# A change to a kernel

A Trainium2 kernel in raw Bass. Each change is traced through the code before it is run; then its result is given, and at the end why.

## The inputs

From the reference program:

~~~python
D_MODEL = 1024
BATCH = 1
SEQ = 1024
DEPTH = 1
DEC_BATCH = 8
DEC_SEQ = 4
PAST_LEN = 1024
PAGE_SIZE = 128
SWA_HEADS = 8
SWA_KV_HEADS = 2
SWA_HEAD_DIM = 64
SWA_GROUP = SWA_HEADS // SWA_KV_HEADS
SWA_WIDTH = SWA_HEADS * SWA_HEAD_DIM
KV_WIDTH = SWA_KV_HEADS * SWA_HEAD_DIM
WINDOW = 128
SWA_SCALE = SWA_HEAD_DIM ** -0.5
CHUNK = 128
CHUNK_GROUPS = 4
CHUNK_GROUP_DIM = 128
CHUNK_WIDTH = CHUNK_GROUPS * CHUNK_GROUP_DIM
MEM_LEN = 256
MEM_HEADS = 4
MEM_HEAD_DIM = 128
MEM_WIDTH = MEM_HEADS * MEM_HEAD_DIM
MEM_SCALE = MEM_HEAD_DIM ** -0.5
N_BRANCH = 3
BRANCH_WIDTH = 512
IN_WIDTH = SWA_WIDTH + 2 * KV_WIDTH + 2 * CHUNK_WIDTH + MEM_WIDTH + N_BRANCH * D_MODEL
PEER_HEADS = 8
PEER_N_KEYS = 128
PEER_N_EXPERTS = PEER_N_KEYS * PEER_N_KEYS
PEER_QUERY_DIM = 256
PEER_HALF = PEER_QUERY_DIM // 2
PEER_TOPK = 16
PEER_BLOCK = 128
EPS = 1e-6
NEG = -1e30
kernel_name = 'gated_chunkmlp_swa_mem_peer_step'
~~~

The reference program's inputs, by name, type and shape:

~~~text
x_prompt: float32 [1, 1024, 1024]
x_sample: float32 [8, 4, 1024]
cache_swa_k: float32 [1, 8, 128, 2, 64]
cache_swa_v: float32 [1, 8, 128, 2, 64]
cache_mem_k: float32 [1, 8, 256, 4, 128]
cache_mem_v: float32 [1, 8, 256, 4, 128]
mem_prompt: float32 [1, 256, 1024]
norm1_g: float32 [1, 1024]
w_in: float32 [1, 1024, 5376]
b_gate: float32 [1, 3, 1024]
swa_sinks: float32 [1, 8]
chunk_norm_g: float32 [1, 512]
chunk_ws: float32 [1, 4, 128, 128]
chunk_bs: float32 [1, 4, 128]
mem_norm_g: float32 [1, 1024]
w_mem_kv: float32 [1, 1024, 1024]
w_branch_out: float32 [1, 3, 512, 1024]
w_out: float32 [1, 1024, 1024]
norm2_g: float32 [1, 1024]
peer_wq: float32 [1, 1024, 2048]
peer_subkeys: float32 [1, 2, 128, 128]
peer_u: float32 [1, 16384, 1024]
peer_v: float32 [1, 16384, 1024]
final_norm_g: float32 [1024]
~~~

## The kernel

This version passes the check below. Parts that the changes do not touch are left out, as marked.

~~~python
from contextlib import ExitStack
import numpy as np
import concourse.bass as bass
from concourse import mybir
F32, U32, BF16 = mybir.dt.float32, mybir.dt.uint32, mybir.dt.bfloat16
ALU = mybir.AluOpType
ACT = mybir.ActivationFunctionType
AX = mybir.AxisListType
P = 128
D = 1024
DC = D // P
PROMPT = 1024
B, T = 8, 4
SAMPLE = B * T
# ... lines 15 to 19 left out
KV = 2
GQ = 4
HEADS = KV * GQ
# ... lines 23 to 25 left out
CG = 4
CW = CG * P
# ... lines 28 to 31 left out
MEM_SCALE = P ** -0.5
NBR = 3
# ... lines 34 to 36 left out
PH = 8
K = 16
NK = 128
EXPERTS = NK * NK
PAIRS = PH // 2
# ... lines 42 to 47 left out
NB = 4
# ... lines 49 to 53 left out
GROUP_TILES = ((0,), (1, 2), (3, 4, 5), (6, 7, 8))
NG = len(GROUP_TILES)
WIDEST = 3 * P
WSLOT = DC * 512
FBANKS = 5
def group_of(t):
    return next(g for g, tiles in enumerate(GROUP_TILES) if t in tiles)
def width(t):
    return SAMPLE if t == PTILES else P
def local(t):
    return P * (t - GROUP_TILES[group_of(t)][0])
def tokens(g):
    return sum(width(t) for t in GROUP_TILES[g])
# ... lines 67 to 83 left out
def front_units(g):
    tiles = GROUP_TILES[g]
# ... lines 86 to 109 left out
    if PTILES in tiles:
# ... lines 111 to 113 left out
        out += [("smp_probs", 0), ("smp_mem_turn", 0), ("smp_mem_soft", 0), ("smp_mix", 0), ("smp_mem_probs", 0)]
# ... lines 115 to 117 left out
    out += [("load_hb", t) for t in tiles]
    out += [("out", t, half) for half in range(2) for t in tiles]
    out += [("square_h", t) for t in tiles]
    out += [("norm_h", t) for t in tiles]
    out += [("turn_h", t) for t in tiles]
    if PTILES in tiles:
        out += [("pack_root", 0)]
# ... lines 125 to 140 stand in the diff
    W = tokens(u[1]) if kind in ("block", "gate", "query") else P
    column = 1.75e-3
    if kind in ("block", "query"):
        return DC * W * column
    if kind == "gate":
        return (DC + BC) * W * column
    if kind in ("chunk", "out", "mem_k", "mem_v"):
        return DC * 512 * column
    return dict(square=0.5, scale=0.5, turn=2.5, values=2.0, chunk_norm=0.5, spatial=2.0, mem_turn=1.0, scores=6.0, exps=1.0,
                divide=2.0, probs=6.0, mix=5.5, keep_k=0.2, knat=0.5, smp_scores=10.0, smp_turn=1.0, smp_soft=1.0, smp_probs=1.5,
                smp_mix=10.0, smp_mem=2.0, smp_mem_turn=1.0, smp_mem_soft=1.0, smp_mem_probs=1.0, smp_mem_mix=2.0, smp_mem_out=0.5,
                square_h=0.5, norm_h=2.0, turn_h=2.0, keys=1.5).get(kind, 0.1)
def waits_a_step(u):
    kind, n = u[0], u[1:]
# ... lines 155 to 158 left out
    if kind == "block" and n[1] in (0, WK + 1):
        return [("turn", feed(GROUP_TILES[n[0]][-1]))]
    if kind == "scores":
        return [("block", group_of(n[0]), WK)]
    if kind == "gate" and n[1] == 0:
        g = n[0]
        last = max(t for t in GROUP_TILES[g] if t < PTILES)
        return [[("mix", last)] + [("smp_mix", 0)] * (g == NG - 1), [("spatial", GROUP_TILES[g][-1])],
                [("mix", last)] + [("smp_mem_out", 0)] * (g == NG - 1)][n[2]]
    if kind == "out":
# ... lines 169 to 180 stand in the diff
    if kind == "smp_mem_turn":
        return [("smp_mem", B - 1)]
    if kind == "smp_mem_mix":
        return [("smp_mem_probs", 0)]
    return [(before, *n)] if before else []
def spread_out(units, steps):
    share = sum(cost(u) for u in units) / steps
# ... lines 188 to 204 left out
def build_steps():
    steps = []
    units = with_first_keys(0)
    at = units.index(("experts", 0, 0)) + 1
    steps += [(None, [u]) for u in units[:at]]
    left = units[at:]
    for g, tiles in enumerate(GROUP_TILES):
        batches = sum(SMP_BATCHES if t == PTILES else BATCHES for t in tiles)
        spread = spread_out(with_first_keys(g + 1), batches - 3) + [[]] * 3 if g + 1 < NG else [[]] * batches
        for t in tiles:
            mine = SMP_BATCHES if t == PTILES else BATCHES
            units = [[] for _ in range(mine)]
            if t == tiles[0]:
                units[0] += left
# ... lines 219 to 228 stand in the diff
                    units[late + k * room // len(ks)].append(u)
            for b in range(mine):
                steps.append((BATCHES * t + b, units[b] + spread.pop(0)))
    steps.append((TOTAL, []))
    return steps
STEPS = build_steps()
UNITS = [u for _, us in STEPS for u in us]
assert len(UNITS) == len(set(UNITS))
def spots(u):
    kind, n = u[0], u[1:]
# ... lines 239 to 250 left out
    if kind in ("smp_mem", "smp_mem_mix"):
# ... lines 252 to 254 left out
    if kind == "turn_h":
        return [("nturn", n[0], h) for h in range(2)]
    if kind in ("block", "values", "chunk", "spatial", "mem_k", "mem_v", "mem_turn", "out", "query"):
        return [u]
    if kind in ("knat", "smp_turn", "smp_mix", "smp_mem_turn", "smp_mem_probs"):
        return [(kind,)]
    return []
def halves(t):
    return (0, 1) if t else (1,)
# ... lines 264 to 269 stand in the diff
        end = tiles[-1]
        out += [(("vc", g), ("chunk", end)), (("u", g), ("block", g, WK + CG))]
        if g == 0:
            out += [(("mem", 0), ("mem_k", 1)), (("mem", 1), ("mem_v", 1))]
        out += [(("q", g), ("block", g, 3)), (("mq", g), ("block", g, 7)), (("kv", g), ("values", end))]
        out += [(("d", g, k), ("gate", g, *divmod(2 * k + (k > 0), NBR))) for k in range(DC * NBR // 2)]
        out += [(("o", g, h), ("out", end, h)) for h in range(2)]
        out += [(("wq", g, r), ("query", g, 4 * r + 3)) for r in range(4)]
    return out
LOADS = weight_loads()
# ... lines 280 to 287 stand in the diff
        XBUF[feed(_t)] = _k
FEEDS = len(XBUF)
def x_before(n):
    same = [m for m in range(n + 1) if XBUF[m] == XBUF[n]]
    return same[-2] if len(same) > 1 else None, len(same)
def offset(n):
    return n * P if n <= MT else local(n - MT)
def rows_of(n):
    return SAMPLE if n == feed(PTILES) else P
# ... lines 297 to 300 left out
class Steps:
    def __init__(self, eng, sem):
        self.eng, self.sem, self.n, self.last = eng, sem, 0, None
    def add(self, ins, signal=None, value=None):
        if signal is None:
            self.n += 1
            signal, value = self.sem, self.n
        self.last = (signal, value)
        return ins.then_inc(signal, 1)
# ... lines 310 to 312 left out
def build(nc, t):
    ctx = ExitStack()
    with ctx:
        def sem(name):
            return ctx.enter_context(nc.semaphore(name))
        ps = ctx.enter_context(nc.psum_tensor("ps", [P, 8, 512], F32))
        def keep(name, *shape, dt=F32):
            whole = (slice(None),) * (1 + len(shape))
            return ctx.enter_context(nc.sbuf_tensor(f"{name}_sb", [P, *shape], dt))[whole]
        ident, idents, iota16 = keep("ident", P), keep("idents", SAMPLE), keep("iota16", K)
        norm1_col, mem_norm_col = keep("norm1_col", DC), keep("mem_norm_col", DC)
        chunk_g, chunk_b = keep("chunk_g", CW), keep("chunk_b", CG, P)
        ws_T, ws_T_smp = keep("ws_T", CG, P), keep("ws_T_smp", CG, SAMPLE)
        gate_b, sinks, smp_sinks = keep("gate_b", DC * NBR), keep("sinks", HEADS), keep("smp_sinks", KV)
        bias = keep("bias", 2 * P)
        norm2_g, final_g, subT = keep("norm2_g", D), keep("final_g", D), keep("subT", 2, NK)
        u_ring, v_ring = keep("u_ring", 2, NB, D), keep("v_ring", 2, NB, D)
        h_buf, n2_cur, diag = keep("h_buf", 2, D), keep("n2_cur", D), keep("diag", 2, NB, P)
        w_ring = keep("w_ring", 2, WSLOT)
# ... lines 332 to 337 left out
        qT = keep("qT", 4, P)
# ... lines 339 to 359 left out
        def at(first, *shape, dt=F32):
            n = int(np.prod(shape)) // (2 if dt == BF16 else 1)
            assert first + n <= 6144
            a = area[:, first:first + n]
            if dt != F32:
                a = a.bitcast(dt)
            if len(shape) == 1:
                return a
            names = "abcd"[:len(shape)]
            return a.rearrange(f"p ({' '.join(names)}) -> p {' '.join(names)}", **{names[k]: shape[k] for k in range(1, len(shape))})
# ... lines 370 to 376 left out
        msc = at(4096, MH, MEM)
        mscT = at(5120, MH, MT, P)
        kcT, cv = at(0, B, P), at(1024, B, KVW)
        cache = at(2048, 2, MH * MEM)
        smp_sT, smp_snT = at(4096, KV, P), at(4352, KV, P)
        smp_s = at(4608, KV, P + SAMPLE)
        smp_pT, smp_pnT = at(4928, KV, P), at(5184, KV, P)
        smp_bias = at(5440, KV, P + SAMPLE)
        knat = at(5760, 2, KVW)
        smp_mT, smp_m, smp_mpT = at(0, MT, P), at(256, MEM), at(512, MT, P)
        merged = at(0, DC, WIDEST)
# ... lines 388 to 394 stand in the diff
        def bank(*name):
            return ps[:, 2 + SPOT[name] % FBANKS, :]
        def free(*name):
            return bank_out[SPOT[name] % FBANKS], SPOT[name] // FBANKS
        def gone(*name):
            return bank_out[SPOT[name] % FBANKS], SPOT[name] // FBANKS + 1
# ... lines 401 to 409 stand in the diff
            "m_ready", "mm_ready", "e_ready", "p_ready", "mp_ready", "kept"))
        smp_in, smp_m_ready, smp_e_ready, smp_p_ready = sem("smp_in"), sem("smp_m_ready"), sem("smp_e_ready"), sem("smp_p_ready")
        cache_in = [sem(f"cache_in{n}") for n in range(2)]
        cache_done = sem("cache_done")
        smp_mm_ready, smp_me_ready, smp_mp_ready = sem("smp_mm_ready"), sem("smp_me_ready"), sem("smp_mp_ready")
        sums_ready = sem("sums_ready")
# ... lines 416 to 422 stand in the diff
        h_in = [sem(f"h_in{n}") for n in range(2)]
        u_in = [[sem(f"u_in{n}{j}") for j in range(NB)] for n in range(2)]
        v_in = [[sem(f"v_in{n}{j}") for j in range(NB)] for n in range(2)]
        dots, gelus, c4_ready, diags, v_mm, v_added = (sem(n) for n in (
            "dots", "gelus", "c4_ready", "diags", "v_mm", "v_added"))
# ... lines 428 to 436 stand in the diff
            return a.unsqueeze(a.ndim).broadcast_to([a.shape[0], *shape])
        def h_count(x):
            return 16 * (x // 2 + (GROUPS if x == PTILES else 1))
# ... lines 440 to 450 stand in the diff
        @block.sync
        def _(sp):
# ... lines 453 to 459 stand in the diff
                    send(w_part(what, 0, 4, DC * P), t["w_b"][b:b + 4].rearrange("n p c m -> p n (c m)"), here)
                elif kind == "kv":
                    send(w_part(what, 0, DC, P), t["w_b"][WK], here)
                    send(w_part(what, DC * P, DC, P), t["w_vvc"][:, :, 0:KVW], here)
                elif kind == "vc":
                    send(w_part(what, 0, DC, CW), t["w_vvc"][:, :, KVW:KVW + CW], here)
                elif kind == "mem":
                    send(w_part(what, 0, DC, MW), t["w_mem"][:, :, k * MW:(k + 1) * MW], here)
                elif kind == "d":
                    send(w_part(what, 0, 2, (DC + BC) * P), t["w_d"][2 * k:2 * k + 2].rearrange("n p c m -> p n (c m)"), here)
                elif kind == "o":
                    send(w_part(what, 0, DC, 512), t["w_out"][:, :, 512 * k:512 * k + 512], here)
                else:
                    send(w_part(what, 0, DC, 512), t["w_q"][:, :, 512 * k:512 * k + 512], here)
            def load_x(x):
                n, g = feed(x), group_of(x)
                before, _ = x_before(n)
# ... lines 477 to 484 stand in the diff
                before, _ = x_before(n)
                if before is not None:
                    sp.wait_ge(f_mm, upto("turn", before, 1))
                send(x_buf[:, XBUF[n], :], t["mem"][m * P:(m + 1) * P, :], x_in[XBUF[n]])
            def values(x):
                if x == PTILES - 1:
                    sp.wait_ge(*gone("values", x))
                    send(t["v_prompt"], v_nat[:, x % 4, :], stored)
                elif x == PTILES:
                    sp.wait_ge(*gone("values", x))
                    send(t["v_sample_new"], v_nat[0:SAMPLE, x % 4, :], stored)
            def chunk_norm(x):
                if x == PTILES:
                    sp.wait_ge(c_ready, x + 1)
                    send(t["vc_out"], vc[0:SAMPLE, local(x) // P, :], vc_stored)
            def mem_k(m):
                sp.wait_ge(*gone("mem_k", m))
                send(t["mk_out"][m * P:(m + 1) * P, :], mk_nat[:, m, :], mem_stored)
            def mem_v(m):
                sp.wait_ge(*gone("mem_v", m))
# ... lines 505 to 508 left out
            def smp_load(_):
                sp.wait_ge(f_mm, upto("mmix", PTILES - 1))
# ... lines 511 to 515 left out
            def make_knat(_):
                sp.wait_ge(*gone("knat"))
                send(t["k_prompt"], knat[:, 0, :], stored)
                send(t["k_sample_new"], knat[0:SAMPLE, 1, :], stored)
            def smp_mem(b):
                if b < B - 1:
                    sp.wait_ge(cache_done, b + 1)
                else:
                    sp.wait_ge(f_mm, upto("smp_mem"))
                load_cache(b + 2)
            def smp_mem_mix(b):
                if B + b + 2 < 2 * B:
                    sp.wait_ge(cache_done, B - 1 + b + 1)
                    load_cache(B + b + 2)
            def load_hb(x):
                g = group_of(x)
                sp.wait_ge(f_mm, upto("proj", g, DC - 1, NBR - 1))
                k = local(x) // P
                send(h_new[0:width(x), k, :], t["x"][x * P:x * P + width(x), :], hb_in[k])
            def square_h(x):
                sp.wait_ge(*gone("out", x, 1))
# ... lines 537 to 554 stand in the diff
                for q in range(1, GROUPS):
                    send(root_h[q * SAMPLE:(q + 1) * SAMPLE, PTILES:TILES], root_h[0:SAMPLE, PTILES:TILES], packed)
            def pack(p):
                sp.wait_ge(chosen, PAIRS * PTILES + p + 1)
                part = slice(p * SAMPLE, (p + 1) * SAMPLE)
                send(i_packed[part, :], i_all[0:SAMPLE, PTILES % 2, part], packed)
                send(g_packed[part, :], g_all[0:SAMPLE, PTILES % 2, part], packed)
            def load_h(x):
                k = local(x) // P
                sp.wait_ge(h_stored[k], 16 * sum(k < len(GROUP_TILES[m]) for m in range(group_of(x) + 1)))
                if x >= 2:
                    sp.wait_ge(y_stored[x % 2], 16 * (x // 2))
                for q in range(GROUPS if x == PTILES else 1):
                    send(h_buf[q * SAMPLE:q * SAMPLE + width(x), x % 2, :], t["y"][x * P:x * P + width(x), :], h_in[x % 2])
            def store_y(x):
                sp.wait_ge(y_ready, x + 1)
                send(t["y"][x * P:x * P + width(x), :], h_buf[0:width(x), x % 2, :], y_stored[x % 2])
            def expert(n):
                if n == TOTAL:
# ... lines 574 to 584 stand in the diff
            for n, units in STEPS:
                if n is not None:
                    expert(n)
                for u in units:
# ... lines 589 to 601 stand in the diff
            sp.wait_ge(mem_stored, 16 * MT)
            sp.wait_ge(vc_stored, 16)
            sp.wait_ge(stored, 16 * (6 + MT))
            sp.wait_ge(y_stored[0], 16 * 5)
            sp.wait_ge(y_stored[1], 16 * 4)
        @block.tensor
# ... lines 608 to 614 stand in the diff
                for h in range(2):
                    pe.wait_ge(*free("turn", n, h))
                    for c in range(4):
                        at_c = (4 * h + c) * P
                        last = tr(bank("turn", n, h)[:, c * P:c * P + R], x_buf[0:R, XBUF[n], at_c:at_c + P], ident[0:R, 0:R])
                    last.then_inc(f_mm, 1)
            def project(g, n):
                W = tokens(g)
# ... lines 623 to 629 left out
                if n == 0:
                    pe.wait_ge(*gone("turn", feed(GROUP_TILES[g][-1]), 1))
# ... lines 632 to 642 left out
            def chunk(x):
                R, W, g = width(x), slice(local(x), local(x) + width(x)), group_of(x)
                wait_w(("vc", g))
                pe.wait_ge(*gone("turn", feed(x), 1))
# ... lines 647 to 661 left out
            def mem_k(m):
                wait_w(("mem", 0))
                if m == 0:
                    pe.wait_ge(*gone("turn", MT, 1))
# ... lines 666 to 679 left out
            def mem_turn(m):
                pe.wait_ge(*gone("mem_k", m))
# ... lines 682 to 685 left out
            def scores(x):
                g, W = group_of(x), slice(local(x), local(x) + P)
                keys = slice(0 if x else P, 2 * P)
                if x == GROUP_TILES[g][0]:
                    pe.wait_ge(*gone("block", g, FU - 1))
                    pe.wait_ge(*gone("block", g, WK))
                    if g:
                        pe.wait_ge(kept, g)
                    else:
                        pe.wait_ge(*gone("mem_turn", MT - 1))
# ... lines 696 to 726 left out
            def mix(x):
                pe.wait_ge(*free("mix", x))
                pe.wait_ge(*gone("values", x))
                for kv in range(KV):
                    part = slice(kv * HD, (kv + 1) * HD)
                    for half in halves(x):
                        pe.wait_ge(*gone("probs", x, kv, half))
# ... lines 734 to 737 left out
                for k in range(2):
                    pe.wait_ge(*gone("mprobs", x, k))
# ... lines 740 to 745 left out
            def make_knat(_):
                pe.wait_ge(*free("knat"))
                tr(bank("knat")[:, 0:KVW], k_T[:, P + local(PTILES - 1):P + local(PTILES - 1) + P], ident[:, :])
                tr(bank("knat")[0:SAMPLE, KVW:2 * KVW], k_T[:, P + S8.start:P + S8.stop], ident[:, :]).then_inc(f_mm, 1)
            def smp_scores(_):
                pe.wait_ge(smp_in, 16 * 3)
                for kv in range(KV):
                    part = slice(kv * HD, (kv + 1) * HD)
                    pe.wait_ge(*free("smp_scores", kv, 0))
# ... lines 755 to 758 left out
                    pe.wait_ge(*free("smp_scores", kv, 1))
# ... lines 760 to 764 left out
            def smp_turn(_):
                pe.wait_ge(*free("smp_turn"))
                for kv in range(KV):
                    pe.wait_ge(*gone("smp_scores", kv, 0))
                    pe.wait_ge(*gone("smp_scores", kv, 1))
# ... lines 770 to 774 left out
            def smp_probs(_):
                pe.wait_ge(smp_p_ready, 1)
                pe.wait_ge(*free("smp_probs", 0))
# ... lines 778 to 780 left out
                pe.wait_ge(*free("smp_probs", 1))
# ... lines 782 to 784 left out
            def smp_mix(_):
                pe.wait_ge(*free("smp_mix"))
                pe.wait_ge(*gone("smp_probs", 0))
                pe.wait_ge(*gone("smp_probs", 1))
# ... lines 789 to 807 left out
            def smp_mem_turn(_):
                pe.wait_ge(*gone("smp_mem"))
# ... lines 810 to 819 left out
            def smp_mem_mix(b):
                n = B + b
                pe.wait_ge(cache_in[n % 2], 16 * (n // 2 + 1))
                if b == 0:
                    pe.wait_ge(*gone("smp_mem_probs"))
# ... lines 825 to 832 left out
            def gate(g, i, j):
# ... lines 834 to 836 left out
                if i == 0 and j == 0:
                    pe.wait_ge(*gone("mix", max(x for x in GROUP_TILES[g] if x < PTILES)))
                    if g == NG - 1:
                        pe.wait_ge(*gone("smp_mix"))
                elif i == 0 and j == 1:
                    pe.wait_ge(u_ready, GROUP_TILES[g][-1] + 1)
                elif i == 0:
                    pe.wait_ge(*gone("mmix", max(x for x in GROUP_TILES[g] if x < PTILES)))
                    if g == NG - 1:
                        pe.wait_ge(*gone("smp_mem_mix"))
# ... lines 847 to 864 left out
            def turn_h(x):
# ... lines 866 to 873 left out
            def query(g, n):
                W = tokens(g)
                wait_w(("wq", g, n // 4))
                w = w_part(("wq", g, n // 4), 0, DC, 512)
                if n == 0:
                    pe.wait_ge(*gone("nturn", GROUP_TILES[g][-1], 1))
                pe.wait_ge(*free("query", g, n))
                for c in range(DC):
                    last = mm(bank("query", g, n)[:, 0:W], w[:, c, n % 4 * P:(n % 4 + 1) * P], xnT[:, c, 0:W],
                              start=c == 0, stop=c == DC - 1)
                last.then_inc(f_mm, 1)
            def keys(x, p):
# ... lines 886 to 896 stand in the diff
                    return
                n -= 1
                x, M = tile_of(n), width(tile_of(n))
                mine = [j for j in range(NB) if j not in on_vector(n)]
                for j in mine:
# ... lines 902 to 904 left out
                        pe.wait_ge(sum_taken, x)
                    pe.wait_ge(v_in[n % 2][j], 16 * (n // 2 + 1))
                    pe.wait_ge(diags, TENSOR_ROWS[NB * n + j + 1])
                    for half in range(2):
# ... lines 909 to 915 stand in the diff
                      smp_mem_probs=smp_mem_probs, smp_mem_mix=smp_mem_mix, gate=gate, out=out, turn_h=turn_h,
                      query=query, keys=keys)
            for n, units in STEPS:
                for u in units:
                    if u[0] in DO:
                        DO[u[0]](*u[1:])
                if n is not None:
                    expert(n)
        @block.scalar
        def _(act):
            fn = nc.scalar.activation
# ... lines 927 to 935 left out
            def project(g, n):
# ... lines 937 to 939 left out
                if n == 0 and g:
                    for k in range(3):
                        act.wait_ge(h_stored[k], 16 * sum(k < len(GROUP_TILES[m]) for m in range(g)))
                    act.wait_ge(n2_ready, GROUP_TILES[g - 1][-1] + 1)
# ... lines 944 to 953 left out
            def values(x):
                R = width(x)
                act.wait_ge(f_mm, upto("values", x))
                if x >= 4:
                    act.wait_ge(f_mm, upto("mix", x - 3))
# ... lines 959 to 973 left out
            def exps(x):
                keys = slice(0 if x else P, 2 * P)
# ... lines 976 to 982 left out
                if x == GROUP_TILES[group_of(x)][0]:
                    act.wait_ge(f_mm, upto("spatial", GROUP_TILES[group_of(x)][-1]))
# ... lines 985 to 989 left out
                for h in range(MH):
                    A.add(fn(msc[:, h, :], bank("mscores", x, h // 2)[:, h % 2 * MEM:(h % 2 + 1) * MEM], ACT.Exp,
                             bias=row[:, 5, h:h + 1], scale=MEM_SCALE, accum_out=row[:, 6, h:h + 1]),
                          *(left("mscores", x, h // 2) if h % 2 else ()))
            def probs(x):
                if x:
                    act.wait_ge(f_mm, upto("mix", x - 1))
# ... lines 997 to 1000 left out
            def mix(x):
# ... lines 1002 to 1013 left out
            def smp_scores(_):
                for kv in range(KV):
                    act.wait_ge(f_mm, upto("smp_scores", kv, 0))
                    A.add(fn(smp_sT[:, kv, :], bank("smp_scores", kv, 0)[:, 0:P], ACT.Copy), *left("smp_scores", kv, 0))
                    act.wait_ge(f_mm, upto("smp_scores", kv, 1))
                    A.add(fn(smp_snT[0:SAMPLE, kv, :], bank("smp_scores", kv, 1)[0:SAMPLE, 0:P], ACT.Copy), *left("smp_scores", kv, 1))
            def smp_soft(_):
# ... lines 1021 to 1024 left out
            def smp_probs(_):
                act.wait_ge(f_mm, upto("smp_probs", 0))
                A.add(fn(smp_pT.rearrange("p a n -> p (a n)"), bank("smp_probs", 0)[:, 0:KV * P], ACT.Copy), *left("smp_probs", 0))
                act.wait_ge(f_mm, upto("smp_probs", 1))
# ... lines 1029 to 1041 left out
            def gate(g, i, j):
                k, W = NBR * i + j, tokens(g)
                act.wait_ge(f_mm, upto("gate", g, i, j))
                if k >= 2:
                    act.wait_ge(*gone("proj", g, *divmod(k - 2, NBR)))
                if g == 0 and k == 0:
                    act.wait_ge(halved, 1)
                A.add(fn(sig[:, k % 2, 0:W], bank("gate", g, i, j)[:, 0:W], ACT.Tanh, bias=gate_b[:, k:k + 1], scale=0.5),
                      *left("gate", g, i, j))
            def square_h(x):
                R, k = width(x), local(x) // P
                act.wait_ge(*gone("out", x, 1))
                act.wait_ge(*gone("out", x, 0))
                A.settle()
                A.add(fn(dump_h[0:R, :], h_new[0:R, k, :], ACT.Square, scale=D ** -0.5, accum_out=mean_h[0:R, x:x + 1]))
                A.settle()
                A.add(fn(root_h[0:R, x:x + 1], mean_h[0:R, x:x + 1], ACT.Sqrt, bias=eps[0:R, :]), h_squared, x + 1)
            def turn_h(x):
                R, W = width(x), slice(local(x), local(x) + width(x))
                for h in range(2):
                    act.wait_ge(f_mm, upto("nturn", x, h))
# ... lines 1063 to 1073 stand in the diff
                A.add(fn(raised[0:R].rearrange("p h k -> p (h k)"), shifted[0:R].rearrange("p h k -> p (h k)"), ACT.Exp),
                      raised_ready, g + 1)
            def make_diag(n):
                if n:
                    x, M = tile_of(n - 1), width(tile_of(n - 1))
# ... lines 1079 to 1081 left out
                    for j in range(NB):
                        if j not in on_vector(n - 1):
                            A.add(fn(diag[:, (n - 1) % 2, j, 0:M], (ident if M == P else idents)[:, :], ACT.Copy,
# ... lines 1085 to 1096 left out
            DO = dict(square=square, block=project, values=values, chunk=chunk, mem_k=mem_k, mem_v=mem_v, exps=exps,
                      probs=probs, mix=mix, keep_k=keep_k, knat=make_knat, smp_scores=smp_scores, smp_soft=smp_soft,
                      smp_probs=smp_probs, smp_mem=smp_mem, smp_mem_soft=smp_mem_soft, smp_mem_probs=smp_mem_probs,
# ... lines 1100 to 1109 left out
        def _(dve):
# ... lines 1111 to 1126 left out
            def scale(n):
# ... lines 1128 to 1130 left out
                V.add(v.tensor_scalar(x_buf[0:R, XBUF[n], :], x_buf[0:R, XBUF[n], :], root_x[0:R, n:n + 1], None, ALU.mult),
                      x_scaled, n + 1)
            def turn(n):
                R, W = rows_of(n), slice(offset(n), offset(n) + rows_of(n))
                col = mem_norm_col if 1 <= n <= MT else norm1_col
                if n > MT and group_of(n - MT):
                    dve.wait_ge(f_mm, upto("query", group_of(n - MT) - 1, 2 * PH - 1))
                for h in range(2):
                    dve.wait_ge(f_mm, upto("turn", n, h))
                    V.add(v.tensor_tensor(xnT[:, 4 * h:4 * h + 4, W], bank("turn", n, h).rearrange("p (c n) -> p c n", c=4)[:, :, 0:R],
# ... lines 1141 to 1146 stand in the diff
                      c_ready, x + 1)
            def spatial(x):
                R, W, g = width(x), slice(local(x), local(x) + width(x)), group_of(x)
                V.settle()
                dve.wait_ge(f_mm, upto("spatial", x))
                if x < PTILES:
                    V.add(v.tensor_tensor(gated, bank("spatial", x).rearrange("p (c n) -> p c n", c=CG), chunk_b[:, :, :], ALU.add),
                          *left("spatial", x))
# ... lines 1155 to 1161 left out
                dve.wait_ge(*gone("block", g, WK + CG))
# ... lines 1163 to 1167 left out
            def scores(x):
                keys = slice(0 if x else P, 2 * P)
# ... lines 1170 to 1191 left out
            def divide(x):
                keys = slice(0 if x else P, 2 * P)
# ... lines 1194 to 1200 left out
                dve.wait_ge(*gone("mscores", x, 1))
# ... lines 1202 to 1212 left out
            def mix(x):
                dve.wait_ge(f_mm, upto("mix", x))
                V.add(v.tensor_copy(feats[:, FQ:FQ + GQ, local(x):local(x) + P], bank("mix", x).rearrange("p (g n) -> p g n", g=GQ)),
                      *left("mix", x))
            S8 = slice(local(PTILES), local(PTILES) + SAMPLE)
            def smp_turn(_):
                dve.wait_ge(smp_in, 16 * 3)
                dve.wait_ge(f_mm, upto("smp_turn"))
                V.add(v.tensor_tensor(smp_s, bank("smp_turn").rearrange("p (k n) -> p k n", k=KV)[:, :, 0:P + SAMPLE],
                                      smp_bias, ALU.add), *left("smp_turn"))
# ... lines 1223 to 1229 left out
            def smp_soft(_):
# ... lines 1231 to 1247 left out
            def smp_mem_soft(_):
                dve.wait_ge(*gone("smp_mem_turn"))
# ... lines 1250 to 1258 left out
            def gate(g, i, j):
                k, W = NBR * i + j, tokens(g)
                if i == 0 and j == gate_order(i)[0]:
                    V.settle()
                    dve.wait_ge(f_mm, upto("mmix", max(x for x in GROUP_TILES[g] if x < PTILES)))
                dve.wait_ge(*gone("gate", g, i, j))
# ... lines 1265 to 1274 left out
            def out(x, half):
                R, k, part = width(x), local(x) // P, slice(half * 512, (half + 1) * 512)
                dve.wait_ge(hb_in[k], 16 * sum(k < len(GROUP_TILES[m]) for m in range(group_of(x) + 1)))
# ... lines 1278 to 1280 left out
            def norm_h(x):
                R, k = width(x), local(x) // P
                if x == 0:
                    dve.wait_ge(consts_in, 16 * len(CONSTS))
# ... lines 1285 to 1288 left out
            def first(x, p):
                g, R = PAIRS * x + p, width(x)
                dve.wait_ge(key_mm, g + 1)
# ... lines 1292 to 1301 left out
            def second(x, p):
# ... lines 1303 to 1314 left out
            def best(x, p):
# ... lines 1316 to 1341 left out
            def found(x, p):
# ... lines 1343 to 1349 left out
            def experts(x, p):
# ... lines 1351 to 1401 left out
            def expert(n):
# ... lines 1403 to 1412 left out
                    return
                if b == 1 and n > 1:
                    take_sum(tile_of(n) - 1)
                dot(n, (2, 3))
# ... lines 1417 to 1424 stand in the diff
                      norm_h=norm_h, first=first, second=second, best=best, found=found, experts=experts)
            for n, units in STEPS:
                if n is not None:
                    expert(n)
                for u in units:
                    if u[0] in DO:
                        DO[u[0]](*u[1:])
# ... lines 1432 to 1438 stand in the diff
            g.affine_select(out=small, in_=small, compare_op=ALU.is_ge, fill=0.0, base=0,
                            pattern=[[0, CG], [1, SAMPLE]], channel_multiplier=-1).then_inc(made, 1)
            def index(n, j):
                a = i_packed if tile_of(n) == PTILES else i_all[:, tile_of(n) % 2, :]
                at_j = NB * batch_in_tile(n) + j
                return bass.IndirectOffsetOnAxis(a[:, at_j:at_j + 1], 0)
            def gather_u(n, half):
# ... lines 1446 to 1448 left out
                elif half == 0 and x < PTILES and b % (BATCHES // PAIRS) == 0:
                    pool.wait_ge(chosen, PAIRS * x + b // (BATCHES // PAIRS) + 1)
                if n >= 2:
                    pool.wait_ge(dots, NB * (n - 2) + 2 * half + 2)
# ... lines 1453 to 1459 stand in the diff
                        pool.wait_ge(v_added, VECTOR_ROWS[done])
                for j in (2 * half, 2 * half + 1):
                    g.indirect_dma_start(v_ring[:, n % 2, j, :], None, t["peer_v"], index(n, j)).then_inc(v_in[n % 2][j], 16)
            for n in range(TOTAL + 1):
# ... lines 1464 to 1481 left out
def kernel(x_prompt, x_sample, cache_swa_k, cache_swa_v, cache_mem_k, cache_mem_v, mem_prompt,
# ... lines 1483 to 1486 left out
    A = np.asarray
# ... lines 1488 to 1516 left out
    sinks = A(swa_sinks)[0]
# ... lines 1518 to 1520 left out
    arrays = dict(
        x=xp, mem=A(mem_prompt)[0], ident=np.eye(P, dtype=f32),
        idents=np.tile(np.eye(SAMPLE, dtype=f32), (P // SAMPLE, 1)), iota16=on_all(np.arange(K, dtype=f32)),
        norm1_col=A(norm1_g)[0].reshape(DC, P).T, mem_norm_col=A(mem_norm_g)[0].reshape(DC, P).T,
        w_vvc=chunked(np.concatenate([w_v, w_vc], 1)), w_mem=chunked(A(w_mem_kv)[0]),
        swa_bias=prompt_bias, smp_bias=sample_bias, chunk_g=on_all(chunk_norm_g),
        chunk_b=on_all(bs).reshape(P, CG, P), chunk_b_smp=on_all(np.tile(bs[:, None, :T], (1, B, 1))).reshape(P, CG, SAMPLE),
        ws_T=ws.transpose(2, 0, 1), ws_T_smp=ws_smp,
        gate_b=A(b_gate)[0].reshape(NBR, DC, P).transpose(2, 1, 0).reshape(P, DC * NBR),
        sinks=on_all(sinks),
        smp_sinks=np.tile(np.repeat(sinks.reshape(KV, GQ), T, axis=1), (1, B)).T,
# ... lines 1532 to 1535 left out
        subT=A(peer_subkeys)[0].transpose(2, 0, 1), norm2_g=on_all(norm2_g), final_g=on_all(final_norm_g),
# ... lines 1537 to 1561 left out
~~~

## The check

Each version is built for the chip and then run in the instruction-level simulator with its race detector on. The run must end, and the outputs must be finite and agree with the reference within bounds. A version can fail by a data race, a semaphore race, a deadlock, NaN or inf, wrong values, a read of memory that it has not written, or a refusal by the build. The simulator fills memory that was never written with NaN and refuses most reads of bytes that still belong to an earlier tile.

## Change 1, to the kernel above

~~~diff
--- before.py
+++ after.py
@@ -125,16 +125,17 @@
     out += [("query", g, n) for n in range(2 * PH)]
     return out
 def key_units(t, p):
-    out = [("load_q", t, p), ("keys", t, p), ("first", t, p), ("second", t, p), ("best", t, p), ("found", t, p), ("experts", t, p)]
+    out = [("keys", t, p)] + [("load_q", t, p + 1)] * (p + 1 < PAIRS)
+    out += [("first", t, p), ("second", t, p), ("best", t, p), ("found", t, p), ("experts", t, p)]
     return out + [("pack", p)] if t == PTILES else out
 def with_first_keys(g):
     out = front_units(g)
     t = GROUP_TILES[g][0]
-    tail = 2 * PH - 4
+    tail = 2 * PH - 5
     out, rest = out[:-tail], out[-tail:]
-    keys = [("load_h", t)] + key_units(t, 0)
+    keys = key_units(t, 0) + [("load_h", t)]
     for n, u in enumerate(rest):
-        out += [u] + keys[n:n + 1]
+        out += keys[n:n + 1] + [u]
     return out
 def cost(u):
     kind = u[0]
@@ -169,12 +170,12 @@
         return [("gate", group_of(n[0]), DC - 1, NBR - 1), ("load_hb", n[0])]
     if kind == "query":
         return [("turn_h", GROUP_TILES[n[0]][-1])]
-    if kind == "load_q":
-        return [("query", group_of(n[0]), 4 * n[1] + 3)]
+    if kind == "keys" and n[1] == 0:
+        return [("query", group_of(n[0]), 3)]
     if kind == "smp_scores":
         return [("smp_load", n[0])]
     before = dict(scale="square", turn="scale", spatial="chunk_norm", exps="scores", probs="divide", mix="probs", square_h="out",
-                  turn_h="norm_h", keys="load_q", smp_turn="smp_scores", smp_soft="smp_turn", smp_probs="smp_soft",
+                  turn_h="norm_h", smp_turn="smp_scores", smp_soft="smp_turn", smp_probs="smp_soft",
                   smp_mix="smp_probs", smp_mem_soft="smp_mem_turn", smp_mem_probs="smp_mem_soft").get(kind)
     if kind == "square_h":
         return [("out", n[0], 1)]
@@ -219,10 +220,11 @@
                 left = []
                 for p in range(1, PAIRS):
                     for k, u in enumerate(key_units(t, p)):
-                        units[(1, 7, 13)[p - 1] + k // 2].append(u)
+                        units[(1, 7, 13)[p - 1] + (k + 1) // 2].append(u)
             if t + 1 in tiles:
                 units[6].append(("load_h", t + 1))
-                late = 17 if t == tiles[0] else 4
+                late = 18 if t == tiles[0] else 4
+                units[late - 2].append(("load_q", t + 1, 0))
                 ks = [u for p in range(PAIRS) for u in key_units(t + 1, p)]
                 room = mine - late - 1
                 for k, u in enumerate(ks):
@@ -264,6 +266,12 @@
 SPOT = {name: n for n, name in enumerate(name for u in UNITS for name in spots(u))}
 def upto(*name):
     return SPOT[name] + 1
+Q_LOAD = {u[1:]: n for n, u in enumerate(u for u in UNITS if u[0] == "load_q")}
+KEYS_DONE = {u[1:]: sum(w[0] == "keys" for w in UNITS[:n]) for n, u in enumerate(UNITS) if u[0] == "load_q"}
+def starts_group(t):
+    return t == GROUP_TILES[group_of(t)][0]
+def q_count(g, p):
+    return 16 * sum(len(GROUP_TILES[m]) - (k == 0) for m in range(g + 1) for k in range(p % 2, PAIRS if m < g else p + 1, 2))
 def weight_loads():
     out = []
     for g, tiles in enumerate(GROUP_TILES):
@@ -280,8 +288,15 @@
 LOAD = {what: n for n, (what, _) in enumerate(LOADS)}
 FREED = {u: n for n, (_, u) in enumerate(LOADS)}
 PARTS = [2 if what[0] == "kv" else 1 for what, _ in LOADS]
+SLOTS_W = 6
+WIDE = LOAD["wq", 0, 3] + 1
+def w_slot(n):
+    return (n - WIDE) % 2 if n >= WIDE else (n - WIDE + 2) % SLOTS_W
+def w_next(n):
+    same = [m for m in range(n + 1, min(n + SLOTS_W + 1, len(LOADS))) if w_slot(m) == w_slot(n)]
+    return same[0] if same else None
 def w_count(n):
-    return 16 * sum(PARTS[n % 2:n + 1:2])
+    return 16 * sum(PARTS[m] for m in range(n + 1) if w_slot(m) == w_slot(n))
 XBUF = {0: 0, 1: 1, 2: 2}
 for _g, _tiles in enumerate(GROUP_TILES):
     for _k, _t in enumerate(_tiles):
@@ -388,7 +403,7 @@
         sig, prod = at(3072, 2, WIDEST), at(3840, WIDEST)
         n2 = [at(first, D) for first in (1536, 2560, 4224)]
         dump_h = at(5248, D, dt=BF16)
-        q_buf = at(0, 4, WIDEST)
+        q_buf = [at(first, 3, 4, P) for first in (0, 3 * 4 * P)]
         h_new = feats.rearrange("p f n -> p (f n)")[:, 0:3 * D].rearrange("p (k d) -> p k d", k=3)
         f_mm = sem("f_mm")
         bank_out = [sem(f"bank_out{n}") for n in range(FBANKS)]
@@ -401,9 +416,9 @@
         def left(*name):
             return gone(*name)
         dve_, act_, made, halved, eps_ready = (sem(n) for n in ("dve_steps", "act_steps", "made", "halved", "eps_ready"))
-        first_in, consts_in = sem("first_in"), sem("consts_in")
+        first_in, second_in, consts_in = sem("first_in"), sem("second_in"), sem("consts_in")
         x_in = [sem(f"x_in{n}") for n in range(3)]
-        w_in = [sem(f"w_in{n}") for n in range(2)]
+        w_in = [sem(f"w_in{n}") for n in range(SLOTS_W)]
         x_squared, x_scaled = sem("x_squared"), sem("x_scaled")
         c_squared, c_ready, u_ready = sem("c_squared"), sem("c_ready"), sem("u_ready")
         m_ready, mm_ready, e_ready, p_ready, mp_ready, kept = (sem(n) for n in (
@@ -416,7 +431,7 @@
         hb_in = [sem(f"hb_in{n}") for n in range(3)]
         h_squared, h_rooted, n2_ready = sem("h_squared"), sem("h_rooted"), sem("n2_ready")
         h_stored = [sem(f"h_stored{n}") for n in range(3)]
-        q_stored = [sem(f"q_stored{n}") for n in range(4)]
+        q_stored = [sem(f"q_stored{n}") for n in range(2)]
         q_in, key_mm, keys_taken = sem("q_in"), sem("key_mm"), sem("keys_taken")
         shifted_ready, raised_ready, chosen = sem("shifted_ready"), sem("raised_ready"), sem("chosen")
         packed = sem("packed")
@@ -428,9 +443,9 @@
         sum_taken, y_squared, y_ready = sem("sum_taken"), sem("y_squared"), sem("y_ready")
         y_stored = [sem(f"y_stored{n}") for n in range(2)]
         mem_stored, vc_stored, stored = sem("mem_stored"), sem("vc_stored"), sem("stored")
-        FIRST = dict(ident=ident, idents=idents, norm1_col=norm1_col, mem_norm_col=mem_norm_col, iota16=iota16,
-                     chunk_g=chunk_g, chunk_b=chunk_b, ws_T=ws_T, ws_T_smp=ws_T_smp[0:SAMPLE],
-                     gate_b=gate_b, sinks=sinks, smp_sinks=smp_sinks)
+        FIRST = dict(ident=ident, norm1_col=norm1_col)
+        SECOND = dict(chunk_g=chunk_g, ws_T=ws_T, ws_T_smp=ws_T_smp[0:SAMPLE], chunk_b=chunk_b, mem_norm_col=mem_norm_col,
+                      gate_b=gate_b, sinks=sinks, idents=idents, iota16=iota16, smp_sinks=smp_sinks)
         CONSTS = dict(subT=subT, norm2_g=norm2_g, final_g=final_g)
         PACKED = 16 * (GROUPS - 1 + 2 * GROUPS)
         def wide(a, *shape):
@@ -440,11 +455,10 @@
         def q_rows(x, p):
             n = PAIRS * (x % 4) + p
             return t["m_scratch"][n // 2, :, n % 2 * 512:n % 2 * 512 + 512]
-        def q_count(g, n):
-            return 16 * sum(len(GROUP_TILES[m]) * (4 if m < g else n // 4 + 1) for m in range(g + 1))
         def w_part(what, first, *shape):
             n = int(np.prod(shape))
-            a = w_ring[:, LOAD[what] % 2, first:first + n]
+            k = w_slot(LOAD[what])
+            a = (w_ring[:, k, :] if k < 2 else (u_ring, v_ring)[k // 2 - 1][:, k % 2].rearrange("p j d -> p (j d)"))[:, first:first + n]
             names = "abcd"[:len(shape)]
             return a.rearrange(f"p ({' '.join(names)}) -> p {' '.join(names)}", **{names[k]: shape[k] for k in range(1, len(shape))})
         block = ctx.enter_context(nc.Block())
@@ -453,7 +467,7 @@
             def send(out, in_, s):
                 return sp.dma_start(out, in_).then_inc(s, 16)
             def load_w(n):
-                what, here = LOADS[n][0], w_in[n % 2]
+                what, here = LOADS[n][0], w_in[w_slot(n)]
                 kind, k = what[0], what[-1]
                 if kind in ("q", "mq", "u"):
                     b = dict(q=0, mq=FM, u=WK + 1)[kind]
@@ -477,8 +491,8 @@
                 if before is not None:
                     sp.wait_ge(f_mm, upto("turn", before, 1))
                 if g:
-                    for k in range(4):
-                        sp.wait_ge(q_stored[k], q_count(g - 1, 12 + k))
+                    for k in range(2):
+                        sp.wait_ge(q_stored[k], q_count(g - 1, 2 + k))
                 send(x_buf[0:width(x), XBUF[n], :], t["x"][x * P:x * P + width(x), :], x_in[XBUF[n]])
             def load_mem(m):
                 n = 1 + m
@@ -537,18 +551,19 @@
                 k = local(x) // P
                 send(t["y"][x * P:x * P + width(x), :], h_new[0:width(x), k, :], h_stored[k])
             def query(g, n):
+                p, k = divmod(n, 4)
+                if k < 3:
+                    return
                 sp.wait_ge(*gone("query", g, n))
-                for x in GROUP_TILES[g]:
-                    if x >= 4:
-                        sp.wait_ge(q_in, 16 * (PAIRS * (x - 4) + n // 4 + 1))
-                    send(q_rows(x, n // 4)[:, n % 4 * P:n % 4 * P + width(x)], q_buf[:, n % 4, local(x):local(x) + width(x)],
-                         q_stored[n % 4])
+                for m, x in enumerate(GROUP_TILES[g]):
+                    if p == 0 and starts_group(x):
+                        continue
+                    if (x - 4, p) in Q_LOAD:
+                        sp.wait_ge(q_in, 16 * (Q_LOAD[x - 4, p] + 1))
+                    send(q_rows(x, p).rearrange("p (k n) -> p k n", k=4)[:, :, 0:width(x)], q_buf[p % 2][:, m, :, 0:width(x)], q_stored[p % 2])
             def load_q(x, p):
-                g = group_of(x)
-                for k in range(4):
-                    sp.wait_ge(q_stored[k], q_count(g, 4 * p + k))
-                if PAIRS * x + p:
-                    sp.wait_ge(key_mm, PAIRS * x + p)
+                sp.wait_ge(q_stored[p % 2], q_count(group_of(x), p))
+                sp.wait_ge(key_mm, KEYS_DONE[x, p])
                 send(qT[:, :, 0:width(x)], q_rows(x, p).rearrange("p (k n) -> p k n", k=4)[:, :, 0:width(x)], q_in)
             def pack_root(_):
                 sp.wait_ge(h_rooted, TILES)
@@ -574,11 +589,6 @@
                     store_y(PTILES)
                 elif batch_in_tile(n) == 5 and n > BATCHES:
                     store_y(tile_of(n) - 1)
-            send(ident[:, :], t["ident"], first_in)
-            for name, a in FIRST.items():
-                if name != "ident":
-                    send(a, t[name], first_in)
-            send(bias[:, :], t["swa_bias"][:, 0, :], first_in)
             DO = dict(load_x=load_x, load_mem=load_mem, values=values, chunk_norm=chunk_norm, mem_k=mem_k, mem_v=mem_v,
                       smp_load=smp_load, knat=make_knat, smp_mem=smp_mem, smp_mem_mix=smp_mem_mix, load_hb=load_hb,
                       square_h=square_h, query=query, load_q=load_q, pack_root=pack_root, pack=pack, load_h=load_h)
@@ -589,13 +599,20 @@
                     if u[0] in DO:
                         DO[u[0]](*u[1:])
                     if u == ("load_x", 0):
+                        for name, a in FIRST.items():
+                            send(a, t[name], first_in)
                         load_w(0)
-                        load_w(1)
+                        for name, a in SECOND.items():
+                            send(a, t[name], second_in)
+                        send(bias[:, :], t["swa_bias"][:, 0, :], second_in)
+                        for n_w in range(1, SLOTS_W):
+                            load_w(n_w)
+                    if u == ("mix", 0):
                         for name, a in CONSTS.items():
                             send(a, t[name], consts_in)
-                    if u in FREED and FREED[u] + 2 < len(LOADS):
+                    if u in FREED and w_next(FREED[u]) is not None:
                         sp.wait_ge(f_mm, upto(*spots(u)[-1]))
-                        load_w(FREED[u] + 2)
+                        load_w(w_next(FREED[u]))
                     if u == ("keep_k", 0):
                         for name in ("k", "v"):
                             send(t[f"{name}_sample_old"], t[f"{name}_cache_rows"][:, T:WINDOW, :], stored)
@@ -608,7 +625,7 @@
         def _(pe):
             mm, tr = nc.tensor.matmul, nc.tensor.transpose
             def wait_w(what):
-                pe.wait_ge(w_in[LOAD[what] % 2], w_count(LOAD[what]))
+                pe.wait_ge(w_in[w_slot(LOAD[what])], w_count(LOAD[what]))
             def turn(n):
                 R = rows_of(n)
                 pe.wait_ge(x_scaled, n + 1)
@@ -886,11 +903,16 @@
                 g, R = PAIRS * x + p, width(x)
                 if g == 0:
                     pe.wait_ge(consts_in, 16 * len(CONSTS))
-                pe.wait_ge(q_in, 16 * (g + 1))
+                if p == 0 and starts_group(x):
+                    pe.wait_ge(*gone("query", group_of(x), 3))
+                    q = q_buf[0][:, 0]
+                else:
+                    pe.wait_ge(q_in, 16 * (Q_LOAD[x, p] + 1))
+                    q = qT
                 if g:
                     pe.wait_ge(keys_taken, g)
                 for k in range(4):
-                    last = mm(ps[0:R, 7, k * NK:(k + 1) * NK], qT[:, k, 0:R], subT[:, k % 2, :], start=True, stop=True)
+                    last = mm(ps[0:R, 7, k * NK:(k + 1) * NK], q[:, k, 0:R], subT[:, k % 2, :], start=True, stop=True)
                 last.then_inc(key_mm, 1)
             def expert(n):
                 if n == 0:
@@ -909,7 +931,7 @@
                         last = mm(ps[0:M, half, :], diag[:, n % 2, j, 0:M], v_ring[:, n % 2, j, half * 512:(half + 1) * 512],
                                   start=opens, stop=closes)
                     last.then_inc(v_mm, 1)
-            pe.wait_ge(first_in, 16 * (len(FIRST) + 1))
+            pe.wait_ge(first_in, 16 * len(FIRST))
             DO = dict(turn=turn, block=project, values=values, chunk=chunk, spatial=spatial, mem_k=mem_k, mem_v=mem_v,
                       mem_turn=mem_turn, scores=scores, probs=probs, mix=mix, knat=make_knat, smp_scores=smp_scores,
                       smp_turn=smp_turn, smp_probs=smp_probs, smp_mix=smp_mix, smp_mem=smp_mem, smp_mem_turn=smp_mem_turn,
@@ -1063,11 +1085,18 @@
                     A.add(fn(xnT[:, 4 * h:4 * h + 4, W], bank("nturn", x, h).rearrange("p (c n) -> p c n", c=4)[:, :, 0:R], ACT.Copy),
                           *left("nturn", x, h))
             def query(g, n):
-                W = tokens(g)
+                (p, k), tiles = divmod(n, 4), GROUP_TILES[g]
                 act.wait_ge(f_mm, upto("query", g, n))
-                if n >= 4:
-                    act.wait_ge(q_stored[n % 4], q_count(g, n - 4))
-                A.add(fn(q_buf[:, n % 4, 0:W], bank("query", g, n)[:, 0:W], ACT.Copy), *left("query", g, n))
+                if p >= 2:
+                    act.wait_ge(q_stored[p % 2], q_count(g, p - 2))
+                if p == 2:
+                    act.wait_ge(key_mm, PAIRS * tiles[0] + 1)
+                full = sum(width(x) == P for x in tiles)
+                A.add(fn(q_buf[p % 2][:, 0:full, k, :], bank("query", g, n)[:, 0:full * P].rearrange("p (m n) -> p m n", m=full), ACT.Copy),
+                      *(left("query", g, n) if full == len(tiles) else ()))
+                if full < len(tiles):
+                    A.add(fn(q_buf[p % 2][:, full, k, 0:SAMPLE], bank("query", g, n)[:, full * P:full * P + SAMPLE], ACT.Copy),
+                          *left("query", g, n))
             def found(x, p):
                 g, R = PAIRS * x + p, width(x)
                 act.wait_ge(shifted_ready, g + 1)
@@ -1141,6 +1170,9 @@
                                           wide(col[:, 4 * h:4 * h + 4], 4, R), ALU.mult), *left("turn", n, h))
             def chunk_norm(x):
                 R, k = width(x), local(x) // P
+                if x == 0:
+                    dve.wait_ge(second_in, 16 * (len(SECOND) + 1))
+                    V.add(v.tensor_scalar(gate_b[:, :], gate_b[:, :], 0.5, None, ALU.mult), halved, 1)
                 dve.wait_ge(c_squared, x + 1)
                 inverse_root(root_c[0:R, x:x + 1], mean_c[0:R, x:x + 1])
                 V.add(v.scalar_tensor_tensor(vc[0:R, k, :], vc[0:R, k, :], root_c[0:R, x:x + 1], chunk_g[0:R, :], ALU.mult, ALU.mult),
@@ -1417,8 +1449,7 @@
                 if b == 3 and n > 3:
                     finish(tile_of(n) - 1)
             V.add(v.memset(eps[:, :], EPS), eps_ready, 1)
-            dve.wait_ge(first_in, 16 * (len(FIRST) + 1))
-            V.add(v.tensor_scalar(gate_b[:, :], gate_b[:, :], 0.5, None, ALU.mult), halved, 1)
+            dve.wait_ge(first_in, 16 * len(FIRST))
             DO = dict(scale=scale, turn=turn, chunk_norm=chunk_norm, spatial=spatial, mem_turn=mem_turn, scores=scores,
                       divide=divide, probs=probs, mix=mix, smp_turn=smp_turn, smp_soft=smp_soft, smp_mix=smp_mix,
                       smp_mem_turn=smp_mem_turn, smp_mem_soft=smp_mem_soft, smp_mem_out=smp_mem_out, gate=gate, out=out,
@@ -1432,7 +1463,7 @@
         @block.gpsimd
         def _(pool):
             g = nc.gpsimd
-            pool.wait_ge(first_in, 16 * (len(FIRST) + 1))
+            pool.wait_ge(second_in, 16 * (len(SECOND) + 1))
             g.affine_select(out=ws_T[:, :, :], in_=ws_T[:, :, :], compare_op=ALU.is_ge, fill=0.0, base=0,
                             pattern=[[0, CG], [1, P]], channel_multiplier=-1).then_inc(made, 1)
             small = ws_T_smp[0:SAMPLE, :, :]
@@ -1453,7 +1484,9 @@
                 for j in (2 * half, 2 * half + 1):
                     g.indirect_dma_start(u_ring[:, n % 2, j, :], None, t["peer_u"], index(n, j)).then_inc(u_in[n % 2][j], 16)
             def gather_v(n, half):
-                if n >= 2:
+                if n < 2:
+                    pool.wait_ge(f_mm, upto("query", 0, 4 * n + 3))
+                else:
                     done = NB * (n - 2) + 2 * half + 2
                     pool.wait_ge(v_mm, TENSOR_ROWS[done])
                     if VECTOR_ROWS[done] > VECTOR_ROWS[done - 2]:
~~~

### Trace

1. Hunks in order.
 - `key_units`, `with_first_keys`: `load_q(t, p+1)` now follows `keys(t, p)`; tail 12 becomes 11, and each key unit precedes its query unit.
 - `waits_a_step`: step rules for `load_q` and `keys`.
 - `build_steps`: offsets `(k + 1) // 2`, late 18, a separate `load_q(t+1, 0)`.
 - `Q_LOAD`, `KEYS_DONE`, `q_count`: new counting, two parities of `q_stored`.
 - `w_slot`, `w_next`, `w_count`: six weight slots up to `WIDE`, then two.
 - `q_buf`: two buffers `[3, 4, P]` at 0 and 1536. Semaphores `second_in`, six `w_in`, two `q_stored`.
 - `FIRST`/`SECOND` split; `w_part` maps slots 2 to 5 to `u_ring` and `v_ring`.
 - Sync: `load_w`, `load_x`, `query`, `load_q`, start-up sends, freeing rule.
 - Tensor: `wait_w`, `keys` reading `q_buf[0][:, 0]` or `qT`. Scalar: `query`. Vector: `chunk_norm(0)` takes the `second_in` wait. Pool: `second_in`, and `gather_v` waits for `n < 2`.

2. Weight slots. Group 0 has vc, u, mem 0, mem 1, q, mq, kv (0 to 6), d 7 to 18, o 19 and 20, wq 21 to 24, so `WIDE` is 25. For n below 25 the slot is (n - 23) mod 6: loads 0 to 5 take slots 1, 2, 3, 4, 5, 0, all distinct. `w_next(0)` is 6, `w_next(17)` is 23, `w_next(18)` is 24. For 19 to 22 no later load within six has slots 2 to 5, so None. Load 23 hands slot 0 to 25, and 24 hands slot 1 to 26. Each load is issued once.

3. Is the size right? A slot is 8 * 512 = 4096 floats; `u_ring[:, k % 2]` is 4 * 1024 = 4096. It fits. `w_count` sums per slot, with kv counting 2. The next load in a slot follows `sp.wait_ge(f_mm, upto(*spots(u)[-1]))`, so a count on one semaphore is not mixed between two loads in flight.

4. Can gathers overwrite weights still being read? The last loads there are o 0, o 1 (`u_ring`), wq 0, wq 1 (`v_ring`). `gather_v(0)` waits for `("query", 0, 3)` and `gather_v(1)` for `("query", 0, 7)`, the last users of wq 0 and wq 1. `gather_u` waits `chosen`, which follows keys (0, 0), which waits `gone("query", 0, 3)`. The Trainium skill's TensorE page states that matmuls start and complete in program order, so the out matmuls are finished by then. These bytes are ordered.

5. Constants. `turn` for the memory tiles reads `mem_norm_col`, now under `second_in`, while the vector engine first waits only for `first_in`. The only printed `second_in` wait of that engine is in `chunk_norm(0)`. Whether that precedes turn 1 depends on the left-out part of `front_units`; the load order vc, u, mem suggests it does. This stays undecided. Scalar's `gate` still waits `halved`, and Pool waits for `second_in` in full before masking `ws_T`.

6. Sync order around the first keys. `front_units(0)` ends with the 16 units query(0, 0) to query(0, 15). `tail = 2 * PH - 5` is 11, so `rest` is query 5 to query 15. `key_units(0, 0)` is keys(0, 0), load_q(0, 1), first, second, best, found, experts, then load_h(0). The loop `out += keys[n:n + 1] + [u]` gives: query 4, keys(0, 0), query 5, load_q(0, 1), query 6, first, query 7, second, query 8, and so on. For group 0 these are placed directly as `(None, [u])` steps up to experts(0, 0), so no spreading changes them.

7. What does load_q(0, 1) wait for? `sp.wait_ge(q_stored[p % 2], q_count(group_of(x), p))` with p = 1, g = 0: m = 0, k in range(1, 2, 2), that is k = 1, giving `len(GROUP_TILES[0]) - 0` = 1, so 16. It waits for `q_stored[1] >= 16`.

8. Who raises `q_stored[1]`? Only `send(..., q_stored[p % 2])` in sync's `query`, and it returns early unless k is 3. For p = 1 that is unit query(0, 7). Query 3 has p = 0, and since tile 0 starts its group, `continue` skips even that store. Queries 4, 5 and 6 return at once. So when sync meets load_q(0, 1), between query 5 and query 6, the value of `q_stored[1]` is 0.

9. Could another queue run sync's later unit? The loop is `for u in units: ... DO[u[0]](*u[1:])` in one `@block.sync` program. The store for query(0, 7) stands after the blocked wait in the same instruction stream, and no other printed block sends to `q_stored`. The wait stands on its issuing sequencer, which the Trainium skill's DMA page says is where semaphore waits happen, before dispatch. The later send can never be reached. This is a self-wait of the sync engine.

10. Would the old arrangement have had this? In the removed code load_q(0, 0) needed queries 0 to 3 only, and load_q(0, 1) came in step 1 or later, after the queries left for step 0. The new order moves load_q(0, 1) ahead of query 7 while its data are columns from queries 4 to 7. The distance needed is at least to query 7's store; the tail puts it two query units short.

11. Consequence. Tensor can continue through query 7, because scalar's p = 1 copies need only `f_mm`, but wait on wq loads: wq 2 (load 23) was issued when 17 was freed, wq 3 when 18 was freed, both earlier. Keys(0, 1) then waits for `q_in >= 16`, which load_q(0, 1) never posts. Nothing outside sync can free it.

12. Remaining places. `q_buf[0]` is rewritten for p = 2 after `key_mm` reaches `PAIRS * tiles[0] + 1` and the stored count, which covers keys(first, 0). `q_buf[1]` covers 1536 to 3072, overlapping n2 at 1536 and 2560, but its first write follows query 4's matmuls, which follow turn_h in tensor order. `keys` waits `keys_taken` at the same g as before, with units still in order for bank 7. The two scalar copies for group 3 write 2 full tiles and 32 columns, bank width 288, within 512.

13. Weighing. The self-wait in steps 6 to 9 is certain on every schedule, since it depends only on the emitted order. The `mem_norm_col` order of step 5 is earlier in the run, but rests on unseen lines and is probably closed. The expected outcome is that the sync engine stops at load_q(0, 1) and the kernel never ends.

Verdict before the run: it deadlocks (chance of passing: 4 in 100).

### Result

The version deadlocked.

~~~text
DeadlockException: Deadlock detected!
simulate(): machine quiescent with 7 timeline(s) still parked — deadlock:
  Core 0: SP waits for an instruction of its own.
  Core 0: SP is stuck at I-132 (EventSemaphore, just before kernel.py:468): q_stored1 (Sem155) is 0 and must be >= 16. SP I-135 (DMACopy, kernel.py:468) would add 16, but comes 2 instructions after this wait, on the same engine; 17 more instructions would add to it.
  Core 0: PE is stuck at I-1476 (EventSemaphore, just before kernel.py:915): q_in (Sem156) is 0 and must be >= 16. SP I-133 (DMACopy, kernel.py:468) would add 16, but comes 1 instruction after I-132, where SP is stuck; 31 more instructions would add to it.
  Core 0: PL is stuck at I-19276 (RegisterMove, just before kernel.py:1485): dots (Sem181) is 0 and must be >= 2. DVE I-11544 (TensorScalarPtr, kernel.py:1407) would add 1, but comes 2 instructions after I-11541, where DVE is stuck; 1055 more instructions would add to it.
  Core 0: DVE is stuck at I-11541 (TensorScalarPtr, kernel.py:1401): h_in0 (Sem163) is 0 and must be >= 16. SP I-141 (DMACopy, kernel.py:468) would add 16, but comes 5 instructions after I-132, where SP is stuck; 7 more instructions would add to it.
  Core 0: ACT is stuck at I-8374 (Activation, kernel.py:1095): q_stored1 (Sem155) is 0 and must be >= 16. SP I-135 (DMACopy, kernel.py:468) would add 16, but comes 2 instructions after I-132, where SP is stuck; 17 more instructions would add to it.
~~~

## Trying a fix

Steps 6 to 9 found it: SP waits at I-132 for `q_stored1` >= 16, which its own I-135, the `query(0, 7)` store, would add. ACT's same wait and the missing `q_in` and `h_in0` follow. Each `load_q(t, 1)` must come after query 7, so the tail becomes 9.

~~~diff
--- before.py
+++ after.py
@@ -132,5 +132,5 @@
     out = front_units(g)
     t = GROUP_TILES[g][0]
-    tail = 2 * PH - 5
+    tail = 2 * PH - 7
     out, rest = out[:-tail], out[-tail:]
     keys = key_units(t, 0) + [("load_h", t)]
~~~

With tail 9, `rest` is queries 7 to 15: `keys(t, 0)` precedes query 7, and `load_q(t, 1)` stands between queries 7 and 8, after its store. All eight key units still fit, and `keys(t, 0)` still precedes query 8, whose copy waits for `key_mm`. `load_q(t, 2)` already follows query 15. The risks are the left-out spreading for groups 1 to 3 and a race in later groups that the stop hid; the printed counts look consistent. Chance of passing: 82 in 100.

The patched version passed the check.

The run confirms that placing `load_q(t, 1)` between queries 7 and 8 ends the self-wait, and that no second fault shows in the simulator; the patched version was not run on a chip. The patch cures the fault. It puts `keys(t, 0)` back between queries 6 and 7, where it stood before change 1, so it gives up the whole two query units by which the change had moved it earlier, in every group. It keeps the rest of the change. The printed lines show no other fault to mend.

## Why change 1 failed

The deciding rule, that one instruction stream cannot pass its own unsatisfied wait, comes from the code and the message. The Trainium skill's DMA page adds that a wait happens on the issuing sequencer before dispatch, so a chip would hang as well (not run). Before the change, `key_units(t, 0)` began with `load_q(t, 0)`, which needed only queries 0 to 3, and `load_q(t, 1)` came after all the queries.

The trace in hindsight. Steps 6 to 9 decided it, by the right cause, and they hold, as do the slots and `WIDE` in step 2.

The result settles step 11: SP never gets past its wait, and PE stops at the keys. Step 5 rested on left-out lines of `front_units`; the patched version has the same `chunk_norm` wait and passed, so the check found no fault there. That settles nothing about the chip.

To carry over. When a change moves a wait earlier in a unit order that one queue executes, or moves a signal that the wait needs later, check that the queue emits, before the wait, every one of its own units whose signal the wait needs.
